# A change to a kernel

A Trainium2 kernel in Tile. Each change is traced through the code before it is run; then its result is given, and at the end why.

## The inputs

From the reference program:

~~~python
D_MODEL = 1024
BATCH = 1
SEQ = 1024
DEPTH = 1
PLE_DIM = 256
HEAD_DIM = 64
FOX_HEADS = 8
SB_HEADS = 8
FOX_WIDTH = FOX_HEADS * HEAD_DIM
SB_WIDTH = SB_HEADS * HEAD_DIM
D_FF = 2816
Q_BLOCK = 128
EPS = 1e-6
FORGET_BIAS_INIT = 2.0
IN_SIZES = (FOX_WIDTH, FOX_WIDTH, FOX_WIDTH, FOX_HEADS, SB_WIDTH, SB_WIDTH, SB_WIDTH, D_MODEL, D_MODEL)
IN_WIDTH = 3 * FOX_WIDTH + FOX_HEADS + 3 * SB_WIDTH + 2 * D_MODEL
kernel_name = "hybrid_fox_stickbreak_macaron_ple"
_drawn_inputs = setup_inputs
def setup_inputs(seed: int = 0) -> dict:
    key = jax.random.key(seed)
    ks = jax.random.split(key, 24)
    def w(k, shape, fan_in):
        return jax.random.normal(k, shape, jnp.float32) * (fan_in ** -0.5)
    def gain(k, shape):
        return 1.0 + 0.05 * jax.random.normal(k, shape, jnp.float32)
    L = DEPTH
    return {
        "x": jax.random.normal(ks[0], (BATCH, SEQ, D_MODEL), jnp.float32),
        "p": jax.random.normal(ks[1], (DEPTH, BATCH, SEQ, PLE_DIM), jnp.float32),
        "ffn1_norm": gain(ks[2], (L, D_MODEL)),
        "ffn1_w_gate": w(ks[3], (L, D_MODEL, D_FF), D_MODEL),
        "ffn1_w_up": w(ks[4], (L, D_MODEL, D_FF), D_MODEL),
        "ffn1_w_down": w(ks[5], (L, D_FF, D_MODEL), D_FF),
        "mix_norm": gain(ks[6], (L, D_MODEL)),
        "w_in": w(ks[7], (L, D_MODEL, IN_WIDTH), D_MODEL),
        "forget_bias": FORGET_BIAS_INIT + 0.1 * jax.random.normal(ks[8], (L, FOX_HEADS), jnp.float32),
        "q_norm": gain(ks[9], (L, HEAD_DIM)),
        "k_norm": gain(ks[10], (L, HEAD_DIM)),
        "w_branch_fox": w(ks[11], (L, FOX_WIDTH, D_MODEL), FOX_WIDTH),
        "w_branch_sb": w(ks[12], (L, SB_WIDTH, D_MODEL), SB_WIDTH),
        "w_out": w(ks[13], (L, D_MODEL, D_MODEL), D_MODEL),
        "ffn2_norm": gain(ks[14], (L, D_MODEL)),
        "ffn2_w_gate": w(ks[15], (L, D_MODEL, D_FF), D_MODEL),
        "ffn2_w_up": w(ks[16], (L, D_MODEL, D_FF), D_MODEL),
        "ffn2_w_down": w(ks[17], (L, D_FF, D_MODEL), D_FF),
        "ple_norm": gain(ks[18], (L, D_MODEL)),
        "w_ple_gate": w(ks[19], (L, D_MODEL, D_MODEL), D_MODEL),
        "w_ple_proj": w(ks[20], (L, PLE_DIM, D_MODEL), PLE_DIM),
    }
def setup_inputs(seed=0):
    import zlib
    import numpy as np
    out = dict(_drawn_inputs(seed))
    spreads = {}
    factors = {'ffn1_norm': 2.688,
     'forget_bias': 33.536,
     'q_norm': 7.221,
     'k_norm': 7.121,
     'ffn2_norm': 3.37,
     'ple_norm': 56.208}
    for name, (base, spread) in spreads.items():
        noise = np.random.default_rng([zlib.crc32(name.encode()), seed]).standard_normal(out[name].shape)
        drawn = base * np.exp(spread * noise) if base else spread * noise
        out[name] = __import__('jax').numpy.asarray(drawn.astype(out[name].dtype))
    for name, factor in factors.items():
        out[name] = (out[name] * factor).astype(out[name].dtype)
    return out
~~~

## The kernel

This version passes the check below. Parts that the changes do not touch are left out, as marked.

~~~python
from contextlib import ExitStack
from itertools import chain as seq, islice
import types
import concourse.bass as bass
import concourse.tile as tile
from concourse import mybir
from concourse._compat import with_exitstack
from concourse.masks import make_identity
F32 = mybir.dt.float32
F32R = mybir.dt.float32r
BF16 = mybir.dt.bfloat16
AF = mybir.ActivationFunctionType
# ... lines 13 to 15 left out
P = 128
S = 1024
D = 1024
FF = 2816
KD = D // P
# ... lines 21 to 27 left out
BUFS = {"X": 2, "H": 4, "RAW": 2, "WH": 3, "WL": 3, "T": 6, "GF": 2, "RN": 2,
        "Q": 2, "KH": 2, "KL": 2, "Y": 2, "PT": 4}
# ... lines 30 to 37 left out
):
    nc = tc.nc
    cp = ctx.enter_context(tc.tile_pool(name="const", bufs=1))
    st = ctx.enter_context(tc.tile_pool(name="stats", bufs=4))
    sb = ctx.enter_context(tc.tile_pool(name="sb", bufs=2))
    pp = ctx.enter_context(tc.tile_pool(name="pp", bufs=2, space=bass.MemoryType.PSUM))
    dp = ctx.enter_context(tc.tile_pool(name="dram", bufs=1, space=bass.MemoryType.DRAM))
# ... lines 45 to 48 left out
    def slot(tag, shape, dt=F32):
        pad = -shape[-1] % 16
        t = sb.tile([*shape[:-1], shape[-1] + pad], dt, tag=tag, bufs=BUFS[tag], name=nm(tag))
        return t[:, :, :shape[-1]] if pad else t
    def stat(shape, tag, bufs=4):
# ... lines 54 to 84 left out
    def split(hi, lo, src, eng_hi, eng_lo, ordered=False):
        a = nc.scalar.copy(hi, src) if eng_hi is nc.scalar else eng_hi.tensor_copy(hi, src)
        b = eng_lo.tensor_sub(lo, src, f(hi))
# ... lines 88 to 92 left out
    def wraw_load(pieces, nk, n, tag="RAW"):
        raw = slot(tag, [P, nk, n])
        c = 0
        for src in pieces:
            w = src.shape[-1]
            nc.sync.dma_start(raw[:, :, c:c + w], src)
# ... lines 99 to 107 left out
    def wlow(raw, hi, nk, n, tag, eng_lo=nc.gpsimd):
        lo = slot(tag, [P, nk, n], F32R)
        if nk == 1:
            parts = [(slice(None), slice(None), slice(i * n // 2, (i + 1) * n // 2)) for i in range(2)]
        else:
            parts = [(slice(None), slice(i * nk // 2, (i + 1) * nk // 2)) for i in range(2)]
        for part in parts:
            ins = eng_lo.tensor_sub(lo[part], raw[part], f(hi[part]))
# ... lines 116 to 134 left out
    pd = dp.tile([KD, P, S], F32, name="p_proj")
# ... lines 136 to 141 left out
    def norm_begin(X, i, half, q, tags=("Q", "Q", "KH", "KH")):
        return {"x": X, "g": gains[:, i, :], "half": half, "q": q, "tags": tags, "w": {}}
    def norm_sq(N, k, eng=nc.gpsimd):
# ... lines 145 to 153 left out
        add = lambda eng: eng.tensor_add(N["acc"], N["acc"], d)
        if eng is None:
            return lambda: add(nc.vector)
        add(eng)
# ... lines 158 to 184 left out
    def norm_low(N, k, eng=nc.vector):
        B = N["B"][k // 4]
        eng.tensor_sub(B[:, 1, k % 4, :], N["x"][:, k, :], f(B[:, 0, k % 4, :]))
    def rows_begin(X, gB):
        return {"rows": True, "x": X, "g": gB, "h": {}, "r": {}}
    def spread(gB):
        ones = slot("T", [1, P])
# ... lines 192 to 198 left out
    def busy(n):
        if not zero:
            zero.append(slot("T", [P, 512], BF16))
# ... lines 202 to 206 left out
    def rows_stat(N, t, tag, first=False):
# ... lines 208 to 214 left out
        else:
            nc.gpsimd.tensor_scalar(ss[:], ss[:], EPS, None, ALU.add)
# ... lines 217 to 224 left out
    def rows_high(N, t, new_bank):
        cs = slice(t * P, (t + 1) * P)
# ... lines 227 to 230 left out
    def rows_low(N, t):
        cs = slice(t * P, (t + 1) * P)
# ... lines 233 to 239 left out
    def load_res(X, src, half, b):
        nc.sync.dma_start(X[half][:, 4 * b:4 * b + 4, :], src[4 * b:4 * b + 4, :, half * 512:half * 512 + 512].rearrange("k p n -> p k n"))
# ... lines 242 to 264 left out
    def up_begin(N, X, gi, F, i):
# ... lines 266 to 270 left out
        elif i == 5:
            F.load(1)
    def up_step(N, X, dst, F, i, t):
# ... lines 274 to 276 left out
        elif i == 4:
# ... lines 278 to 282 left out
        elif i == 5:
            if t == 0:
                norm_sum(N[0], bank("pt"))
            elif t == 2:
# ... lines 287 to 291 left out
        elif i == 6:
# ... lines 293 to 302 left out
            if t == 3:
                for add in N[0].pop("adds"):
                    add()
    def up_first(N, F):
# ... lines 307 to 313 left out
        F.sums(1, nc.vector)
# ... lines 315 to 334 left out
    HOMES = {"12": ("T",) * 4, 3: "H", 5: "X", 6: "H", 7: ("T",) * 4, 4: "X"}
    UP_TAGS = {"raw": {0: ("GF", "RN"), 1: ("WH", "WH"), 2: ("RAW", "RAW"), 3: ("WH", "WH"), 4: ("KH", "KL")}, "sum": {1: "WH", 2: "KL", 3: "KL"}, "hl": ("WL", "WL", "WL", "KL") + ("PT",) * 4 + ("WL", "WL", "WL", "PT"), "B": HOMES}
    PR = ((0, 0, (0, 0)), (1, 1, (0, 0)), (4, 2, (0, 1)), (3, 3, (1, 1)), (6, 4, (0, 1)), (5, 5, (1, 1)), (2, 6, (1, 0)))
    def block_sums(out, g1, g2, tags, eng=nc.gpsimd):
        s12, s34 = (slot(t, [P, 2, 512]) for t in tags)
        eng.tensor_add(s12[:, 0, :], g1[:, 1, :], g2[:, 1, :])
        eng.tensor_sub(s12[:, 1, :], s12[:, 0, :], g1[:, 0, :])
        eng.tensor_sub(s34[:, 0, :], g1[:, 0, :], g1[:, 1, :])
        eng.tensor_sub(s34[:, 1, :], g2[:, 0, :], s12[:, 1, :])
# ... lines 344 to 346 left out
    def make_down(wdown, hid, chunks, scale, sum_tags):
# ... lines 348 to 354 left out
        def wd_block(c, k, dh, tags):
            out = []
            for (j0, j1), tag in zip(pairs(c), tags):
# ... lines 358 to 361 left out
        def wd_sub(o, a, b):
            for x_, y_, z_ in zip(o, a, b):
                nc.vector.tensor_sub(x_, y_, z_)
        def wd_sums(c, m):
            if m == 1:
                D_[c, "t1"] = [slot(sum_tags[0], [P, 2, 512])[:, 0:j1 - j0, :] for j0, j1 in pairs(c)]
                wd_sub(D_[c, "t1"], D_[c, 0, 1], D_[c, 0, 0])
            elif m == 2:
                D_[c, "t2"] = [slot(sum_tags[1], [P, 2, 512])[:, 0:j1 - j0, :] for j0, j1 in pairs(c)]
                wd_sub(D_[c, "t2"], D_[c, 1, 1], D_[c, "t1"])
            elif m == 3:
                wd_sub(D_[c, 0, 1], D_[c, 1, 1], D_[c, 0, 1])
            else:
                wd_sub(D_[c, 1, 0], D_[c, 1, 0], D_[c, "t2"])
        def load_hid(c, i, held=None):
            raw = A_[c, i] = []
            tags = (("GF", "RN"), ("KH", "KL"), ("Q", "Q"))[(7 * c + i) % 3]
            for (j0, j1), tag in zip(pairs(c), tags):
                if held is not None and j1 == chunks[c][1]:
                    j1 -= 1
                t = slot(tag, [P, 2, 512])[:, 0:j1 - j0, :]
                nc.sync.dma_start(t, hid[j0:j1, :, PR[i][0], :].rearrange("j p n -> p j n"))
                raw.append(t)
            if held is not None:
                raw.append(held)
        def operand(c, i, which, k, src):
            if (c, i) not in OP:
                OP[c, i] = slot("H", [P, 2, 4, 512], F32R), slot("H", [P, 2, 4, 512], F32R)
            o = OP[c, i][which]
            n = src.shape[1]
            split(o[:, 0, k:k + n, :], o[:, 1, k:k + n, :], src, nc.scalar, nc.vector)
            return k + n
        def prep(c, i):
            wt = D_[c, *((0, 0), (1, 0), ("t2",), ("t1",), (1, 1), (0, 1), (1, 0))[i]]
            for which, src in ((1, wt), (0, A_.pop((c, i), ()))):
                k = 0
                for s in src:
                    k = operand(c, i, which, k, s)
            if c + 1 < len(chunks):
                if i == 3:
                    wd_block(c + 1, 0, 0, ("WH", "WH"))
                    wd_block(c + 1, 1, 0, (("RAW", "RAW"), ("WL", "WL"))[(c + 1) % 2])
                elif i == 5:
                    wd_block(c + 1, 0, 1, ("T", "T"))
                    wd_block(c + 1, 1, 1, ("T", "T"))
        def product(c, i, X):
            g = 0 if i in (0, 2, 5, 6) else 1
            fresh = i in (0, 1, 3)
            if fresh:
                groups[g] = [bank(t) for t in (("sc", "sc", "sc", "av"), ("pt", "pf", "pt", "pf"))[g]]
            act, wt = OP.pop((c, i))
            nk = chunks[c][1] - chunks[c][0]
            half, d = PR[i][2]
            def matmuls(t):
                n = 0
                for a, b in ((0, 0), (0, 1), (1, 0)):
                    for k in range(nk):
                        pe(nc.tensor.matmul(groups[g][t][:], wt[:, b, k, t * P:(t + 1) * P], act[:, a, k, :], start=(fresh and n == 0), stop=(i in (6, 1, 4) and n == 3 * nk - 1), skip_group_check=True))
                        n += 1
            def evict(t):
                xs = X[half][:, d * 4 + t, :]
                if scale == 1.0:
                    nc.vector.tensor_add(xs, groups[g][t][:], xs)
                else:
                    nc.vector.scalar_tensor_tensor(xs, groups[g][t][:], scale, xs, ALU.mult, ALU.add)
            return matmuls, evict
        def sums(c, i):
            if c and i < 2 or i in (3, 4):
                wd_sums(c, (1, 2, None, 3, 4)[i])
        return types.SimpleNamespace(sums=sums, wd_block=wd_block, wd_sums=wd_sums, load_hid=load_hid, operand=operand, prep=prep, product=product, chunks=chunks)
    def up_order(nm_):
        seqn = [(2, 1), (1, 5), (2, 2), (1, 6), (1, 7), (2, 6), (2, 5), (1, 3), (2, 7), (1, 4)]
        for n in range(3, nm_ - 1):
            seqn += [(n, 1), (n - 1, 4), (n, 2), (n - 1, 3), (n, 6), (n, 5), (n, 7)]
        n = nm_ - 1
        return seqn + [(n, 1), (n - 1, 4), (n, 2), (n, 6), (n, 5), (n, 7), (n - 1, 3), (n, 3), (n, 4)]
    def make_up(N, src, nm_, tags, first_fn, first_done=None, over=None):
        B = {}
        W, hls, E = {}, {}, {}
        turns = {"hl": 0}
        def load(n):
            W[n] = {"r": [slot(t, [P, 4, 256]) for t in tags["raw"].get(n, (("WH", "WH"), ("KH", "KL"))[n % 2])]}
            for kh in range(2):
                nc.sync.dma_start(W[n]["r"][kh][:], src(n)[:, 4 * kh:4 * kh + 4, :])
# ... lines 446 to 454 stand in the diff
            ps = bank_of["plain", f_]
            i = 12 * parts[0]
            for kh in parts:
                hl, rb = hls[0, ((1, 2), (5, 4))[f_][kh]], B[("12", 3)[kh]] if half else N[0]["B"][kh]
                for a, b in ((0, 0), (1, 0), (0, 1)):
                    for k in range(4):
                        pe(nc.tensor.matmul(ps[:], hl[:, a, k, :], right(rb, b, k), start=(i == 0), stop=(i == 23)))
                        i += 1
            if i == 24 and out:
                silu(f_, half)
        def silu(f_, half):
            if 0 not in E:
                E[0] = [slot(t, [P, 2, 512]) for t in ("GF", "RN")]
# ... lines 468 to 479 stand in the diff
            if m == (2 if n == 3 else 1) and n > 2:
                sums(n, nc.vector if n == 3 else nc.gpsimd)
            k = turns["hl"]
            turns["hl"] += 1
            tag = tags["hl"][k] if k < len(tags["hl"]) else tags.get("cycle", ("WL", "WL", "WL", "Q", "Q", "PT"))[k % 6]
            hl = hls[n, m] = slot(tag, [P, 2, 4, P], F32R)
            split(hl[:, 0], hl[:, 1], part(n, m), nc.scalar, eng)
            if m == 2 and n > 2:
                last_sum(n)
            if m == 3:
                if n + 2 < nm_:
                    load(n + 2)
                elif over is not None:
                    over(n + 2 - nm_)
        bank_of = {}
        def product(n, m, cols=slice(0, 512)):
            key = (n, {1: "b", 6: "b", 7: "b", 4: "b", 2: "a", 5: "d", 3: "d"}[m])
            if m in (1, 2, 5):
                bank_of[key] = bank({"b": "sc", "a": "pt", "d": "pf"}[key[1]])
            ps = bank_of[key]
            first, final = m in (1, 2, 5), m in (4, 2, 3)
            hl = hls[n, m]
            if cols.stop == 512:
                del hls[n, m]
            i = 0
            for a, b in ((0, 0), (0, 1), (1, 0)):
                for k in range(4):
                    pe(nc.tensor.matmul(ps[:, cols], hl[:, a, k, :], right(B[m], b, k)[:, cols], start=(first and i == 0), stop=(final and i == 11), skip_group_check=True))
                    i += 1
            return ps
        def home(m):
            tag = tags["B"][m]
            if isinstance(tag, str):
                return slot(tag, [P, 2, 4, 512], F32R)
            return [slot(x_, [P, 2, 512], F32R) for x_ in tag]
        def right(t, b, k):
            if isinstance(t, list):
                return t[2 * b + k // 2][:, k % 2, :]
            return t[:, b, k, :]
        def rows():
            return "rows" in N[0]
        def cut(t, a, j):
            return t[:, a, :, j * P:(j + 1) * P] if rows() else t[:, a, j:j + 1, :]
        def pieces(m, a, j):
            t = B[m]
            if not isinstance(t, list):
                return [(slice(0, 4), cut(t, a, j))]
            if rows():
                return [(slice(2 * i, 2 * i + 2), t[2 * a + i][:, :, j * P:(j + 1) * P]) for i in range(2)]
            return [(slice(0, 1), t[2 * a + j // 2][:, j % 2:j % 2 + 1, :])]
        def high(m, j, src):
            for ks, hi in pieces(m, 0, j):
                nc.scalar.copy(hi, src[:, ks] if len(src.shape) == 3 and src.shape[1] > 1 else src)
        def low(m, j, src, eng=nc.vector):
            for (ks, hi), (_, lo) in zip(pieces(m, 0, j), pieces(m, 1, j)):
                eng.tensor_sub(lo, src[:, ks] if src.shape[1] > 1 else src, f(hi))
        C = {}
        def w(j, i):
            if rows():
                return C["w", j][:, i]
            norm_at(N[1], j)
            return N[1]["w"][j][:, i:i + 1, :]
        def h0(j, i):
            return N[0]["x"][:, 4 * i + j:4 * i + j + 1, :]
        def diff(j):
            if not rows():
                return h0(j, 0)
            if ("t1", j // 2) not in C:
                C["t1", j // 2] = slot(("RN", "GF")[j // 2], [P, 2, 4, P])
            return C["t1", j // 2][:, j % 2]
        def combo_a(j):
            if j == 0:
                B[1], B[2] = N[0]["B"]
                B[3] = home(3)
                B["12"] = home("12")
            if rows():
                C["w", j] = slot(tags["w"][j], [P, 2, 4, P])
                for i in range(2):
                    C["turn"] = C.get("turn", 0) + 1
                    nc.scalar.copy(w(j, i), turn(N[1]["h"][j], i, bank(("pf", "av", "pf", "sc", "pt", "av", "pt", "sc")[C["turn"] - 1])))
            else:
                norm_mul(N[1], j)
                norm_mul(N[1], j + 4)
            high("12", j, w(j, 0))
            high(3, j, w(j, 1))
        def combo_b(j, eng=None):
            if eng is not None:
                low("12", j, w(j, 0), eng)
            else:
                low(3, j, w(j, 1))
        def combo_t(j):
            if j == 0:
                B[5] = home(5)
            d = diff(j)
            if rows():
                nc.vector.tensor_sub(d, w(j, 0), f(cut(B[1], 0, j)))
                nc.vector.tensor_sub(d, d, f(cut(B[1], 1, j)))
            else:
                nc.vector.tensor_sub(d, w(j, 0), d)
            high(5, j, d)
        def combo_l(j):
            low(5, j, diff(j))
        def combo_u(j):
            nc.vector.tensor_sub(w(j, 0), w(j, 1), w(j, 0))
            nc.vector.tensor_sub(w(j, 1), w(j, 1), diff(j))
            if j == 0:
                B[6] = home(6)
            high(6, j, w(j, 1))
        def combo_s(j, m):
            if m == 6:
                low(6, j, w(j, 1))
                return
            if j == 0:
                B[7] = home(7)
            high(7, j, w(j, 0))
            low(7, j, w(j, 0))
        def combo_d(j):
            if rows():
                nc.vector.tensor_sub(w(j, 0), f(cut(B[2], 0, j)), w(j, 1))
                nc.vector.tensor_add(w(j, 0), w(j, 0), f(cut(B[2], 1, j)))
            else:
                nc.vector.tensor_sub(w(j, 0), h0(j, 1), w(j, 1))
        def combo_e(j):
            if j == 0:
                B[4] = home(4)
            high(4, j, w(j, 0))
# ... lines 606 to 626 stand in the diff
        wdown = wd[0].rearrange("(j k p) n -> k p j n", k=2, p=P)
        LA = 4
        nm_ = 2 * NF
        seqn = up_order(nm_)
        U = make_up(N, lambda n: wsrc[n % 2][:, :, n // 2 * 256:n // 2 * 256 + 256], nm_, tags, AF.Silu)
        E = U.E
        def evict(n, m, ps):
            up, j = n % 2, n // 2
            if m == 1:
                E[n] = [slot(t, [P, 2, 512]) for t in (("GF", "RN"), ("Y", "Y"))[up]]
            e1, e2 = E[n]
            if m == 1:
                nc.scalar.copy(e1[:, 0, :], ps[:])
            elif m == 6:
                nc.scalar.copy(e1[:, 1, :], ps[:])
            elif m == 7:
                nc.scalar.copy(e2[:, 1, :], ps[:])
                nc.vector.tensor_add(e2[:, 1, :], e2[:, 1, :], U.bank_of[n, "d"][:])
            elif m == 2:
                nc.vector.tensor_add(e1[:, 0, :], e1[:, 0, :], ps[:])
            elif m == 3:
                nc.vector.tensor_add(e1[:, 1, :], e1[:, 1, :], ps[:])
            if not up:
                if m == 7:
                    nc.scalar.activation(e2[:, 1, :], e2[:, 1, :], AF.Silu)
                elif m == 4:
                    nc.scalar.activation(e2[:, 0, :], ps[:], AF.Silu)
                elif m == 3:
                    nc.scalar.activation(e1[:], e1[:], AF.Silu)
                return
            g1, g2 = E[n - 1]
            if m == 7:
                nc.vector.tensor_mul(g2[:, 1, :], g2[:, 1, :], e2[:, 1, :])
            elif m == 4:
                nc.vector.tensor_mul(g2[:, 0, :], g2[:, 0, :], ps[:])
                nc.sync.dma_start(hid[j, :, 1:3, :], g2[:])
            elif m == 3:
                nc.vector.tensor_mul(g1[:], g1[:], e1[:])
                nc.sync.dma_start(hid[j, :, 0, :], g1[:, 0, :])
        def hidden_sums(n, tags):
            j = n // 2
            block_sums(hid[j], *E[n - 1], tags)
            del E[n], E[n - 1]
        down = make_down(wdown, hid, [(0, 4), (4, 7), (7, 11)], 0.5, ("Y", "PT"))
        manual[0] = True
        with tc.manual_schedule():
            U.evict = evict
            entry(U)
            for s, (n, m) in enumerate(seqn):
                evict(n, m, U.product(n, m))
                U.begin(s)
                if s + LA < len(seqn):
                    U.prep(*seqn[s + LA])
                if n % 2 and m == (4 if n == 1 else 3) and n < nm_ - 1:
                    hidden_sums(n, ("PT", "PT"))
                if s + LA < len(seqn):
                    if seqn[s + LA] == (nm_ - 2, 3):
                        down.wd_block(0, 0, 0, ("WH", "WH"))
                        down.load_hid(0, 0)
                if (n, m) == (nm_ - 1, 7):
                    down.wd_block(0, 1, 0, ("RAW", "RAW"))
                    down.load_hid(0, 1)
                    down.prep(0, 0)
                elif (n, m) == (nm_ - 1, 3):
                    down.wd_block(0, 0, 1, ("T", "T"))
                    down.wd_block(0, 1, 1, ("T", "T"))
            down.load_hid(0, 2)
            X = [slot("X", [P, KD, 512]) for _ in range(2)][::-1]
            def load_resid(half):
                for b in range(2):
                    load_res(X, resid, half, b)
            claim(X[1])
            load_resid(0)
            steps = [(c, i) for c in range(len(down.chunks)) for i in range(7)]
            for s, (c, i) in enumerate(steps):
                if s and s + 2 < len(steps):
                    down.load_hid(*steps[s + 2])
                if s != 1 and s + 1 < len(steps):
                    down.prep(*steps[s + 1])
                matmuls, evict_down = down.product(c, i, X)
                if s == 1:
                    load_resid(1)
                if s == 0:
# ... lines 710 to 713 left out
                    hidden_sums(nm_ - 1, ("KH", "KL"))
# ... lines 715 to 721 left out
                for t in range(4):
                    matmuls(t)
                    evict_down(t)
                    if t == 1 and s != 1 and s + 1 < len(steps):
                        down.sums(*steps[s + 1])
# ... lines 727 to 730 left out
    def wload_nat(w, cols, tags=(("WH", "WL"), ("WH", "WL")), eng_lo=nc.gpsimd):
        n = sum(b - a for a, b in cols)
        return [wload([kp(w)[:, 4 * kh:4 * kh + 4, a:b] for a, b in cols], 4, n, tags[kh], eng_lo) for kh in range(2)]
    ALT = (("T", "GF"), ("T", "RN"))
# ... lines 735 to 738 left out
    def mix_nat(cols, tags):
        n = sum(b - a for a, b in cols)
        return [wload([kp(win)[:, 4 * kh:4 * kh + 4, a:b] for a, b in cols], 4, n, tags[kh]) for kh in range(2)]
# ... lines 742 to 770 left out
    def v_units(col, extra, cell, new_bank=fill_bank):
        n = 256 + extra
        add_load(cell, lambda: mix_nat([(col, col + n)], NAT))
        def unit(t):
# ... lines 775 to 780 left out
            src = ps[:, :256].rearrange("p (h d) -> p h d", h=4)
            split(v2[:, t, :, 0:HD], v2[:, t, :, HD:P], src, nc.scalar, nc.vector)
# ... lines 783 to 785 left out
    def fox_qk_units(pair, cell, tags=NAT, sq_tag="PT", new_bank=fill_bank):
        add_load(cell, lambda: mix_nat([(FQ + pair * P, FQ + pair * P + P), (FK + pair * P, FK + pair * P + P)], tags))
        def unit(t):
# ... lines 789 to 796 left out
            src = ps[:, :256].rearrange("p (s h d) -> p s h d", s=2, h=2)
            sq = slot(sq_tag, [P, 256])
            nc.scalar.activation(sq[:].rearrange("p (h s d) -> p s h d", s=2, h=2), src, AF.Square)
            nc.scalar.copy(N[:, q].rearrange("p h s d -> p s h d"), src)
            nc.vector.reduce_sum(cell["ss"][half][:, q, :], sq[:].rearrange("p (g d) -> p g d", g=4), axis=AX.X)
            if q == 3:
                ss = cell["ss"][half][:].rearrange("p a b -> p (a b)")
                nc.vector.tensor_scalar(ss, ss, 1.0 / HD, EPS, ALU.mult, ALU.add)
# ... lines 805 to 808 left out
    def new_stacks():
        return slot("Q", [P, S], F32R), slot("KH", [P, S], F32R), slot("KL", [P, S], F32R)
    def fill_stacks(stacks, ps, cs, gain=None):
        Q, KH, KL = stacks
        a, b = slice(0, HD), slice(HD, P)
        if gain is None:
            nc.scalar.copy(KH[:, cs], ps[:])
            nc.vector.tensor_sub(KL[:, cs], ps[:], f(KH[:, cs]))
        else:
            nc.scalar.activation(KH[:, cs], ps[:], AF.Copy, scale=gain[:])
            nc.vector.scalar_tensor_tensor(KL[:, cs], ps[:], gain[:], f(KH[:, cs]), ALU.mult, ALU.subtract)
        for dst, src in ((Q[a, cs], KH[a, cs]), (Q[b, cs], KL[a, cs]), (KH[a, cs], KH[b, cs]), (KL[a, cs], KL[b, cs])):
            nc.sync.dma_start(f(dst), f(src))
    def fox_stack_units(cell, hh, out_cell, new_bank=fill_bank, pause=1.5):
        def unit(half):
            if half == 0:
                out_cell["st"] = new_stacks()
            cs = slice(half * 512, half * 512 + 512)
# ... lines 827 to 834 left out
    def sb_stack_units(head, out_cell):
        c0 = head * HD
        add_load(out_cell, lambda: wload([kp(win)[:, :, SQ + c0:SQ + c0 + HD], kp(win)[:, :, SK + c0:SK + c0 + HD]], KD, P))
        def unit(half):
# ... lines 839 to 843 left out
            fill_stacks(out_cell["st"], ps, slice(half * 512, half * 512 + 512))
# ... lines 845 to 858 left out
    def p_units(d, pT, new_bank):
        cell = {}
        add_load(cell, lambda: wload([kp(w_ple_proj[0])[:, :, d * 512:d * 512 + 512]], 2, 512))
        def fetch():
            weights(cell, 1)
            for k in range(2):
                pT[k] = slot("RAW", [P, S])
                nc.sync.dma_start(pT[k][:], p[0, 0, k * P:(k + 1) * P, :])
            return
            yield
# ... lines 869 to 874 left out
        def unit(t):
# ... lines 876 to 888 left out
            if half:
                nc.sync.dma_start(pd[4 * d + m], o[:].rearrange("p h n -> p (h n)"))
        units = [(6 * 0.216, unit(t)) for t in range(NT)]
        return [(0.0, fetch())] + [(0.0, operand(k)) for k in range(2)] + units if d == 0 else units
    def forget_logs(wk):
# ... lines 894 to 898 left out
        e, d, s, s2, acc = (wk[:, i, :] for i in range(5))
        nc.scalar.activation(e, y, AF.Abs)
        nc.scalar.activation(e, e, AF.Exp, scale=-1.0)
        nc.vector.tensor_scalar(d, e, 2.0, None, ALU.add)
        nc.vector.reciprocal(d, d)
        nc.vector.tensor_mul(s, e, d)
        nc.vector.tensor_mul(s2, s, s)
        nc.vector.tensor_scalar(acc, s2, 2.0 / 17, 2.0 / 15, ALU.mult, ALU.add)
        for i in range(6, -1, -1):
            nc.vector.tensor_mul(acc, acc, s2)
            nc.vector.tensor_scalar(acc, acc, 2.0 / (2 * i + 1), None, ALU.add)
# ... lines 910 to 940 left out
    pend, late = [], []
    def flush():
        while late:
            late.pop(0)()
    def scores(step, fill):
        step["pr"] = []
        Q, KH, KL = step["st"]["st"]
        fox = step["fox"]
        def row(i):
# ... lines 950 to 952 left out
            T = slot("T", [P, S])
            if fox:
# ... lines 955 to 957 left out
                nc.gpsimd.tensor_add(T[:, d0:n], fb[:, d0:n], mask_fox[:])
                nm_ = 0
            else:
                G = slot(("GF", "RN")[i % 2], [P, S])
            for a in range(na) if fox else range(na - 1, -1, -1):
                c0, c1 = a * w, (a + 1) * w
                ps = bank("sc")
                q = Q[:, i * P:(i + 1) * P]
                pe(nc.tensor.matmul(ps[:, :w], q, KH[:, c0:c1], start=True, stop=False))
                pe(nc.tensor.matmul(ps[:, :w], q, KL[:, c0:c1], start=False, stop=True))
                if fox:
                    for x0, x1, add in ((c0, min(c1, d0), fb), (max(c0, d0), c1, T)):
                        if x0 < x1:
                            nc.vector.tensor_tensor_reduce(T[:, x0:x1], add[:, x0:x1], ps[:, x0 - c0:x1 - c0], -1.0, m[:, nm_ - 1:nm_] if nm_ else 3e38, ALU.add, ALU.min, m[:, nm_:nm_ + 1])
                            nm_ += 1
                else:
                    nc.scalar.activation(G[:, c0:c1], ps[:, :w], AF.Sigmoid, scale=-(HD ** -0.5))
                    nc.scalar.activation(T[:, c0:c1], ps[:, :w], AF.Sigmoid, scale=HD ** -0.5)
            if fox:
                nc.scalar.activation(T[:, :n], T[:, :n], AF.Exp, bias=m[:, nm_ - 1:nm_], scale=-1.0, accum_out=l[:])
                nc.vector.reciprocal(l[:], l[:])
                nc.gpsimd.tensor_mul(T[:, :n], T[:, :n], l[:].broadcast_to([P, n]))
            else:
                nc.gpsimd.affine_select(T[:, d0:n], T[:, d0:n], [[-1, P]], ALU.is_ge, 0.0, base=-1, channel_multiplier=1)
                def part(kp, T=T, G=G, n=n, d0=d0):
                    c0 = kp * 256
                    c1 = min(c0 + 256, n)
                    z0 = max(c0, 1)
                    if c1 == n:
                        z1 = max(d0, 1)
                        g = G[:, z1:n][:, ::-1]
                        scan(g, g, mask_sb[:, z1 - d0:P][:, ::-1], 1.0, ALU.mult, ALU.max)
                        if z0 < d0:
                            g = G[:, z0:d0][:, ::-1]
                            scan(g, g, g, G[:, d0:d0 + 1], ALU.mult, ALU.bypass)
                        c1 = n - 1
                    else:
                        g = G[:, z0:c1][:, ::-1]
                        scan(g, g, g, G[:, c1:c1 + 1], ALU.mult, ALU.bypass)
                    nc.gpsimd.tensor_mul(T[:, c0:c1], T[:, c0:c1], G[:, c0 + 1:c1 + 1])
                pend.extend((step["id"], -kp, lambda kp=kp, part=part: part(kp)) for kp in range(step["c"], -1, -1))
                pend.sort(key=lambda e: e[:2])
            step["pr"].append(T)
# ... lines 1001 to 1007 left out
    def apply(step, fill):
# ... lines 1009 to 1070 left out
        def add():
# ... lines 1072 to 1074 left out
            if hh == 1 and c % 2 and not step["last"]:
                cs = slice(c // 2 * 512, c // 2 * 512 + 512)
# ... lines 1077 to 1084 left out
        late.append(add)
# ... lines 1086 to 1088 left out
    def mix_start():
        mx["v"], mx["qk"] = {}, {}
        mx["u1"] = v_units(FV + 256, NH, mx["v"], wide_bank)
        tags = (("T", "Y"), ("T", "Y"))
        mx["u2"] = fox_qk_units(FOX_PAIRS[0], mx["qk"], tags, "KH", wide_bank)
        q0 = FOX_PAIRS[0] * P
        pieces = [[kp(win)[:, 4 * kh:4 * kh + 4, a:a + n] for a, n in cols] for cols in (((FV + 256, 256 + NH),), ((FQ + q0, P), (FK + q0, P))) for kh in range(2)]
# ... lines 1096 to 1099 left out
        def load_qk(i):
            if i == 0:
                raws["qk"] = [wraw_load(pieces[2 + kh], 4, 256, ("KH", "KL")[kh]) for kh in range(2)]
        cycle = ("WL", "WL", "WL", "Q", "Q", "PT")
        hl = ["WL", "WL", "WL", "KL"] + ["PT"] * 4 + ["WL", "WL", "WL", "PT"]
        hl += [cycle[k % 6] for k in range(12, 7 * NG - 6)] + ["WL", "WH", "WH", "Q"]
        tags_g = {"raw": UP_TAGS["raw"], "sum": UP_TAGS["sum"], "hl": hl,
                  "B": {"12": "H", 3: "H", 5: "X", 6: ("T",) * 4, 7: ("T", "T", "Y", "Y"), 4: "X"}}
        F = make_up(N, lambda n: kp(win)[:, :, GFOX + n * 256:GFOX + n * 256 + 256], NG, tags_g, AF.Sigmoid, gate_out, load_qk)
        E = F.E
        def evict(n, m, ps):
# ... lines 1111 to 1115 left out
            elif m == 6:
                nc.scalar.copy(e1[:, 1, :], ps[:])
            elif m == 7:
# ... lines 1119 to 1121 left out
            elif m == 2:
                nc.vector.tensor_add(e1[:, 0, :], e1[:, 0, :], ps[:])
            elif m == 3:
# ... lines 1125 to 1127 left out
            elif m == 4:
# ... lines 1129 to 1135 left out
        def end():
# ... lines 1137 to 1139 left out
            for s, (n, m) in enumerate(seqn):
# ... lines 1141 to 1146 left out
                elif s == L - 5:
                    mx["v"]["w"] = [wsplit(raws["v"][kh], 4, 256 + NH, ("T", "WL")) for kh in range(2)]
                elif s == L - 2:
# ... lines 1150 to 1157 left out
    def attention():
# ... lines 1159 to 1184 left out
        sums = forget_logs(wk)
        run_all(p0[:1] + u2)
        forget_sums(sums)
# ... lines 1188 to 1223 left out
        for h in range(16):
# ... lines 1225 to 1243 left out
            for c in range(4):
# ... lines 1245 to 1249 left out
                rows = scores(step, take)
                turns = apply(prev.pop(0), take) if len(prev) == 2 else iter(())
                next(rows)
                run(islice(turns, (1, 2, 1, 1)[c]))
                run(rows)
# ... lines 1255 to 1263 left out
        for half in range(2):
            cs = slice(half * 512, half * 512 + 512)
# ... lines 1266 to 1288 left out
    def fox_branch_units():
# ... lines 1290 to 1292 left out
        def unit(m, half):
            if half == 0:
                A.append(slot(("Q", "KH", "KL", "Y", "GF")[m], [P, S]))
# ... lines 1296 to 1302 left out
    def first_entry(F):
        X = [slot("X", [P, 4, D]) for _ in range(2)]
# ... lines 1305 to 1356 left out
        F.sums(1, nc.vector)
# ... lines 1358 to 1388 left out
    tags = {"raw": {1: ("KH", "KL")}, "sum": {}, "w": ("Q", "Q", "KH", "KL"), "hl": ("WL", "WL", "WL", "WH") + ("PT",) * 4 + ("WL", "WL", "WL", "PT"), "B": {"12": "X", 3: ("T",) * 4, 5: "H", 6: "H", 7: "X", 4: "X"}}
# ... lines 1390 to 1393 left out
    nc.vector.tensor_scalar(gqk[0:HD, :], gqk[0:HD, :], HD ** -0.5, None, ALU.mult)
    attention()
    od = dp.tile([4, P, 7, 512], F32, name="branch_sums")
    xm = dp.tile([KD, P, S], F32, name="x_mix")
    xe = dp.tile([KD, P, S], F32, name="x_end")
    for m in range(5, KD):
        w = wload([kp(w_branch_fox[0])[:, :, m * P:(m + 1) * P]], 4, P)
        A.append(slot(("RN", "Q", "KH")[m - 5], [P, S]))
        for half in range(2):
            ps = bank(("sc", "sc", "sc", "pf", "pt", "pf")[2 * (m - 5) + half])
            run(branch_steps(ps, 0, m, half, w))
            gated(A[m][:, half * 512:half * 512 + 512], ps, 0, m, half)
    oproj = make_down(w_out[0].rearrange("(j k p) n -> k p j n", k=2, p=P), od, [(0, 4)], 1.0, ("WH", "PT"))
    Xm = [slot("X", [P, KD, 512]) for _ in range(2)][::-1]
    gs = {}
    def load_gate(m):
        gs[m] = slot(("T", "T", "T", "T", "KL", "Q", "T", "T")[m], [P, 2, 512])
        nc.sync.dma_start(gs[m][:], gd[KD + m].rearrange("p (h n) -> p h n", h=2))
        if KD + m in raw_gates:
            nc.scalar.activation(gs[m][:], gs[m][:], AF.Sigmoid)
    load_gate(0)
    w = wload([kp(w_branch_sb[0])[:, :, 0:P]], 4, P)
    for m in range(KD):
        nw = None
        if m + 1 < KD:
            load_gate(m + 1)
            nw = wload([kp(w_branch_sb[0])[:, :, (m + 1) * P:(m + 2) * P]], 4, P)
        if 1 < m < 6:
            load_res(Xm, xd, *((1, 1), (1, 0), (0, 0), (0, 1))[m - 2])
        if m == 4:
            oproj.wd_block(0, 0, 0, ("Y", "Y"))
        elif m == 6:
            oproj.prep(0, 0)
        elif m == 7:
            oproj.wd_block(0, 1, 0, ("RAW", "RAW"))
        g = gs[m]
        for half in range(2):
            ps = ps1()
            run(branch_steps(ps, 1, m, half, w))
            nc.vector.tensor_mul(g[:, half, :], g[:, half, :], ps[:])
            nc.vector.tensor_add(g[:, half, :], g[:, half, :], A[m][:, half * 512:half * 512 + 512])
            if m % 2 == 0 and half == 0:
                oproj.operand(0, 0, 0, m // 2, g[:, 0:1, :])
        if m % 2 and m < KD - 1:
            nc.sync.dma_start(od[m // 2, :, 1:3, :], g[:])
            block_sums(od[m // 2], gs[m - 1], g, ("PT", "PT"))
        w = nw
    N = []
    def second_entry(F):
        oproj.wd_block(0, 0, 1, ("T", "T"))
        oproj.load_hid(0, 1, gs[7][:, 0:1, :])
        nc.sync.dma_start(od[3, :, 2, :], gs[7][:, 1, :])
        oproj.prep(0, 1)
        oproj.wd_block(0, 1, 1, ("WL", "WL"))
        s12 = block_sums(od[3], gs[6], gs[7], ("PT", "PT"), nc.vector)
        oproj.load_hid(0, 2, s12[:, 1:2, :])
        for i in range(7):
            if 0 < i < 5:
                oproj.load_hid(0, i + 2)
            if 1 < i < 6:
                oproj.prep(0, i + 1)
            matmuls, evict = oproj.product(0, i, Xm)
            if i == 0:
                for t in range(4):
                    matmuls(t)
                oproj.wd_sums(0, 1)
                oproj.wd_sums(0, 2)
                oproj.prep(0, 2)
                for t in range(4):
                    evict(t)
                continue
            up_begin(N, Xm, 1, F, i)
            for t in range(4):
                matmuls(t)
                evict(t)
                if t == 1 and 1 < i < 6:
                    oproj.sums(0, i + 1)
                up_step(N, Xm, xm, F, i, t)
        up_first(N, F)
    def ple_start():
# ... lines 1474 to 1491 stand in the diff
        def evict(n, m, ps):
            if m == 1:
                E[n] = [slot(t, [P, 2, 512]) for t in (("Y", "Y") if n == 2 else ("GF", "RN"))]
            e1, e2 = E[n]
            if m == 1:
                nc.scalar.copy(e1[:, 0, :], ps[:])
            elif m == 6:
                nc.scalar.copy(e1[:, 1, :], ps[:])
            elif m == 7:
                nc.scalar.copy(e2[:, 1, :], ps[:])
                nc.vector.tensor_add(e2[:, 1, :], e2[:, 1, :], F.bank_of[n, "d"][:])
                nc.scalar.activation(e2[:, 1, :], e2[:, 1, :], AF.Sigmoid)
            elif m == 2:
                nc.vector.tensor_add(e1[:, 0, :], e1[:, 0, :], ps[:])
                if n == 3:
                    nc.scalar.activation(e1[:, 0, :], e1[:, 0, :], AF.Sigmoid)
            elif m == 3:
                nc.vector.tensor_add(e1[:, 1, :], e1[:, 1, :], ps[:])
                hs = h1 if n == 3 else slice(0, 2)
                nc.scalar.activation(e1[:, hs], e1[:, hs], AF.Sigmoid)
            elif m == 4:
# ... lines 1513 to 1527 stand in the diff
                evict(n, m, F.product(n, m))
                F.begin(s)
                if s + 4 < len(seqn):
                    F.prep(*seqn[s + 4])
                for fn, *args in AT.get(s, ()):
                    fn(*args)
            for cols in (slice(0, 256), slice(256, 512)):
                ps = F.product(3, 4, cols)
                nc.scalar.activation(E[3][1][:, 0, cols], ps[:, cols], AF.Sigmoid)
                finish(3, 1, h0, cols, False)
        return types.SimpleNamespace(begin=begin, step=lambda i, t: up_step(N, Xs, xe, F, i, t), end=end)
    ffn(N, ffn2_w_gate, ffn2_w_up, ffn2_w_down, xm, ad[1], UP_TAGS, second_entry, ple_start())
_INS = ["x", "x_rows", "p", "ffn1_norm", "ffn1_w_gate", "ffn1_w_up", "ffn1_w_down", "mix_norm", "w_in",
        "forget_bias", "q_norm", "k_norm", "w_branch_fox", "w_branch_sb", "w_out", "ffn2_norm",
        "ffn2_w_gate", "ffn2_w_up", "ffn2_w_down", "ple_norm", "w_ple_gate", "w_ple_proj"]
_OUTS = [((1, 1024, 1024), "float32")]
def kernel(**inputs):
    import numpy as _np
    import concourse.bacc as _bacc
    import concourse.tile as _tile
    from concourse import mybir as _mybir
    from concourse.bass_utils import run_bass_kernel_spmd as _run
    nc = _bacc.Bacc("TRN2", target_bir_lowering=False, num_devices=1, dynamic_dma_scratch_size=1024)
    arrays, args = {}, []
    for name in _INS:
        a = inputs[name.split("_rows")[0]]
        if name in ("x", "p"):
            a = _np.swapaxes(a, -1, -2)
        elif name in ("mix_norm", "ffn2_norm", "ple_norm"):
            a = _np.swapaxes(_np.reshape(a, (1, KD, P)), 1, 2)
        a = _np.ascontiguousarray(a)
        arrays[f"in_{name}_dram"] = a
        args.append(nc.dram_tensor(f"in_{name}_dram", a.shape, _mybir.dt.from_np(a.dtype), kind="ExternalInput").ap())
    for i, (shape, dtype) in enumerate(_OUTS):
        dt = _mybir.dt.from_np(_np.dtype(dtype))
        args.append(nc.dram_tensor(f"out_{i}_dram", shape, dt, kind="ExternalOutput").ap())
    with _tile.TileContext(nc) as tc:
        tile_hybrid_decoder_layer(tc, *args)
    r = _run(nc, [arrays], core_ids=[0])
    got = tuple(r.results[0][f"out_{i}_dram"] for i in range(len(_OUTS)))
    return _np.ascontiguousarray(_np.swapaxes(got[0], 1, 2))
~~~

## The check

Each version is built for the chip and then run in the instruction-level simulator with its race detector on. The run must end, and the outputs must be finite and agree with the reference within bounds. A version can fail by a data race, a semaphore race, a deadlock, NaN or inf, wrong values, a read of memory that it has not written, or a refusal by the build. The simulator fills memory that was never written with NaN and refuses most reads of bytes that still belong to an earlier tile. Tile gives a tile its slot at its first write; tiles of one tag take their slots in the order in which the code first writes them, while other ready work may be reordered; a deadlock over slots is found when the kernel is built. The race detector takes semaphore waits and drains, with what follows from them, as order. Queue order serves between TensorE's matmuls and transposes, except in the row-tile case below; on another engine it does not order a compute instruction's write after an earlier compute instruction's read, whatever the distance. It also counts as data races, when nothing orders them, two engines on one PSUM bank and 32-partition quadrant, reads included; two matmuls from different row tiles of one tiling mode into one bank and quadrant; and two Pool instructions in which different Q7 cores both read or both write the same 16 partitions, the cores being counted from each operand's start partition. A wait on an engine's compute instruction covers its earlier compute instructions. Most reads of SBUF or PSUM bytes last written under another tensor's name are refused, padding included.

## Change 1, to the kernel above

~~~diff
--- before.py
+++ after.py
@@ -446,9 +446,9 @@
         def part(n, m):
             r = W[n]["r"]
             one, two = slice(0, P), slice(P, 256)
-            if m in (6, 7):
-                return W[n]["s"][:, 7 - m]
-            return {1: r[0][:, :, one], 5: r[0][:, :, two], 2: r[1][:, :, one], 3: r[1][:, :, one], 4: r[1][:, :, two]}[m]
+            if m == 6 or m == 5 and "s" in W[n]:
+                return W[n]["s"][:, m - 5]
+            return {1: r[0][:, :, one], 5: r[0][:, :, two], 7: r[0][:, :, two], 2: r[1][:, :, one], 3: r[1][:, :, one], 4: r[1][:, :, two]}[m]
         def plain(f_, half, parts=(0, 1), out=True):
             if parts[0] == 0:
                 bank_of["plain", f_] = bank(("pt", "pf")[f_])
@@ -468,12 +468,15 @@
             nc.scalar.activation(E[0][f_][:, half, :], bank_of.pop(("plain", f_))[:], first_fn)
             if first_done is not None and half:
                 first_done(0, f_, E[0][f_])
-        def sums(n, eng=nc.gpsimd):
+        def sums(n, eng=nc.gpsimd, split_=False):
+            a21 = part(n, 5)
             W[n]["s"] = slot(tags["sum"].get(n, "RAW"), [P, 2, 4, P])
-            a11, a21, a22, s3, s2 = part(n, 1), part(n, 5), part(n, 4), part(n, 7), part(n, 6)
-            eng.tensor_sub(s3, a11, a21)
-            eng.tensor_add(a21, a21, a22)
-            eng.tensor_sub(s2, a21, a11)
+            eng.tensor_add(part(n, 5), a21, part(n, 4))
+            eng.tensor_sub(part(n, 6), part(n, 5), part(n, 1))
+            if not split_:
+                third_sum(n, eng)
+        def third_sum(n, eng):
+            eng.tensor_sub(part(n, 7), part(n, 1), part(n, 7))
         def last_sum(n, eng=nc.gpsimd):
             eng.tensor_sub(part(n, 2), part(n, 2), part(n, 6))
         def prep(n, m, eng=nc.vector):
@@ -606,21 +609,20 @@
             low(4, j, w(j, 0))
         def begin(s):
             if s == 0:
+                sums(2, nc.vector, True)
                 for q in range(4):
                     combo_s(q, 7)
-            elif s == 1:
-                sums(2, nc.vector)
             elif s == 2:
                 last_sum(1, nc.vector)
+            elif s == 3:
+                third_sum(2, nc.vector)
+            elif s == 7:
                 last_sum(2, nc.vector)
-            if rows():
-                if 1 < s < 6:
-                    combo_d(s - 2)
-            elif 0 < s < 3:
-                combo_d(2 * s - 2)
-                combo_d(2 * s - 1)
-            if 2 < s < 7:
-                combo_e(s - 3)
+            for j in range(4):
+                if s == (j + 2 if rows() else 2 + j // 2):
+                    combo_d(j)
+            if 3 < s < 8:
+                combo_e(s - 4)
         return types.SimpleNamespace(a=combo_a, b=combo_b, t=combo_t, l=combo_l, u=combo_u, s=combo_s, load=load, prep=prep, sums=sums, last_sum=last_sum, plain=plain, silu=silu, product=product, begin=begin, E=E, B=B, bank_of=bank_of)
     def ffn(N, wg, wu, wd, resid, hid, tags, entry, tail):
         wsrc = [kp(w[0]) for w in (wg, wu)]
@@ -1474,18 +1476,18 @@
         N, Xs, T = [], [], {}
         tags_p = {"raw": UP_TAGS["raw"], "sum": UP_TAGS["sum"], "hl": UP_TAGS["hl"], "cycle": ("WL", "WL", "WL", "PT", "PT", "PT"),
                   "B": {"12": "H", 3: "H", 5: "X", 6: ("T",) * 4, 7: "H", 4: "X"}}
-        def fetch(n, i, *tags):
-            r = T[n, i] = [slot(tag, [P, 2, 512]) for tag in tags]
-            for t, src in zip(r, (pd, xe)):
-                nc.sync.dma_start(t[:], src[2 * n + i].rearrange("p (h n) -> p h n", h=2))
+        def fetch(n, i, tag, x=False):
+            t = T[(n, i, "x") if x else (n, i)] = slot(tag, [P, 2, 512])
+            nc.sync.dma_start(t[:], (xe if x else pd)[2 * n + i].rearrange("p (h n) -> p h n", h=2))
         def finish(n, i, h=slice(0, 2), cols=slice(0, 512), add_in_dma=True):
             e = E[n][i][:, h, cols]
-            nc.vector.tensor_mul(e, e, T[n, i][0][:, h, cols])
+            nc.vector.tensor_mul(e, e, T[n, i][:, h, cols])
+            queue = nc.gpsimd if add_in_dma else nc.sync
             if add_in_dma:
-                nc.gpsimd.dma_start(e, xe[2 * n + i].rearrange("p (h n) -> p h n", h=2)[:, h, cols], accum_op=ALU.add)
+                queue.dma_start(e, xe[2 * n + i].rearrange("p (h n) -> p h n", h=2)[:, h, cols], accum_op=ALU.add)
             else:
-                nc.vector.tensor_add(e, e, T[n, i][1][:, h, cols])
-            nc.sync.dma_start(out[0, (2 * n + i) * P:(2 * n + i + 1) * P, :].rearrange("p (h n) -> p h n", h=2)[:, h, cols], e)
+                nc.vector.tensor_add(e, e, T[n, i, "x"][:, h, cols])
+            queue.dma_start(out[0, (2 * n + i) * P:(2 * n + i + 1) * P, :].rearrange("p (h n) -> p h n", h=2)[:, h, cols], e)
         F = make_up(N, lambda n: kp(w_ple_gate[0])[:, :, n * 256:n * 256 + 256], 4, tags_p, AF.Sigmoid)
         E = F.E
         h0, h1 = slice(0, 1), slice(1, 2)
@@ -1513,15 +1515,16 @@
                 nc.scalar.activation(e2[:, 0, :], ps[:], AF.Sigmoid)
         F.evict = evict
         late = (slice(0, 512), False)
-        AT = {4: [(fetch, 0, 1, "Q"), (finish, 0, 0)], 6: [(finish, 0, 1), (fetch, 1, 0, "KH"), (fetch, 1, 1, "KH")], 8: [(fetch, 2, 1, "T")],
-              9: [(finish, 1, 0)], 10: [(fetch, 3, 0, "Q", "Q")], 11: [(finish, 1, 1), (fetch, 2, 0, "KH", "KH")], 12: [(fetch, 3, 1, "T", "T")],
-              13: [(finish, 2, 1)], 14: [(finish, 3, 0, h0)], 16: [(finish, 3, 1, h1, *late)], 17: [(finish, 2, 0, slice(0, 2), *late), (finish, 3, 0, h1, *late)]}
+        AT = {4: [(finish, 0, 0)], 5: [(fetch, 2, 1, "T")], 6: [(finish, 0, 1), (fetch, 1, 0, "Q"), (fetch, 1, 1, "Q"), (fetch, 3, 0, "KH"), (fetch, 3, 0, "KH", True)],
+              7: [(fetch, 3, 1, "T")], 9: [(finish, 1, 0)], 10: [(fetch, 3, 1, "Q", True)], 11: [(finish, 1, 1)], 12: [(fetch, 2, 0, "Q")],
+              13: [(finish, 2, 1)], 14: [(finish, 3, 0, h0), (fetch, 2, 0, "T", True)], 16: [(finish, 3, 1, h1, *late)], 17: [(finish, 2, 0, slice(0, 2), *late), (finish, 3, 0, h1, *late)]}
         def begin(i, X):
             if not Xs:
                 Xs.extend(X)
             up_begin(N, X, 2, F, i)
         def end():
             fetch(0, 0, "T")
+            fetch(0, 1, "T")
             up_first(N, F)
             seqn = up_order(4)
             for s, (n, m) in enumerate(seqn[:-1]):
~~~

### Trace

1. The hunks in order.
 - `part`: index 5 becomes `s[:, 0]` once `"s"` exists, 6 becomes `s[:, 1]`, and 7 becomes `r[0][:, :, two]`.
 - `sums`: writes a21+a22 into the sum tile, and splits off `third_sum`, which works in place in the raw tile.
 - `begin`: `sums(2)` moves to s=0, `third_sum(2)` is at s=3, `last_sum(2)` at s=7, `combo_d` for non-rows at s=2,3, and `combo_e` at s=4..7.
 - `fetch`/`finish`: one tile per call, `pd` under `T[n, i]` and `xe` under `T[n, i, "x"]`. Output DMAs that follow an accumulating DMA go on gpsimd.
 - `AT`/`end`: new schedule over tags Q, KH and T, with an extra `fetch(0, 1, "T")`.

2. The algebra of `sums`. `a21 = part(n, 5)` runs before `W[n]["s"]` is set, so it is `r[0]` two. Then s0 = a21+a22, s1 = s0−a11, and `third_sum` gives a11−a21 in `r[0]` two. The old code gave s3 = a11−a21, a21 += a22, s2 = a21−a11. The three values match, all [P,4,128]. Does `n=0` change? `plain` uses products 1, 2, 5 and 4 of `hls[0, ...]`, no visible call makes `sums(0)`, so its 5 stays raw a21.

3. Is any part prepared before its sum? For nm_ large, seqn is (2,1),(1,5),(2,2),(1,6),(1,7),(2,6),(2,5),(1,3),(2,7),(1,4),(3,1),(2,4),(3,2),(2,3),(3,6),(3,5),(3,7). `prep` at s takes index s+4, after `begin(s)`. So (2,6) is prepared at s=1 and (2,5) at s=2, both after the s=0 sums. (2,7) is prepared at s=4, after `third_sum` at s=3. (2,3) is prepared at s=9 (s=12 in the ple order), after `last_sum(2)` at s=7. For n=3 the sums come in `prep(3,2)`, ahead of (3,6), (3,5) and (3,7). Later n do it in `prep(n,1)`. Every operand is written before its read.

4. Does `third_sum` overwrite a21 under an unfinished read? The reader is the `tensor_add` that makes s0. The next subtract reads s0 and so must wait for that add's completion; `third_sum` follows on the same engine. The pending-read question closes through that wait. Its output and in1 are the same access pattern, elementwise, so the overlap is exact. On Pool all operands start at partition 0, so each core stays on its own 16 partitions.

5. Lifetimes of raw and sum tiles. `r[0]` now lives until `prep(n,7)`, while `load(n+2)` is issued in `prep(n,3)`. For n=1, (1,7) is prepared at s=0 and `load(3)` comes at s=3. For n=2, (2,7) is at s=4 and `load(4)` at s=9. For a middle n=6, (6,7) precedes (6,3) in seqn. The sum tile now ends sooner, at `prep(n,5)` or `last_sum(n)`. With UP_TAGS, sum2 takes KL from s=0 and is released after s=7; sum3 takes KL at s=8 and raw4 KL at s=9: two slots, enough. In the first FFN the sums use RAW: s1 until s=2, s2 from s=0 to s=7, s3 at s=8, at most two. Does sums(2) at s=0 stall Vector on raw2? Indices 0 and 2 of seqn, (2,1) and (2,2), lie ahead of the loop's lookahead and already need raw2 loaded.

6. `combo_d` and `combo_e`. Non-rows: d(0), d(1) at s=2, d(2), d(3) at s=3, e(0) at s=4. `combo_d` overwrites w(j,0), last read in `combo_s(j,7)` at s=0. `home(4)` wants an X slot; the last `h0` read of N[0]'s X is d(3) at s=3, before e(0). Rows: d(j) at s=j+2, e(j) at s=j+4. The first product with m=4 is (1,4) at s=9, while e(3) is at s=7. B[4] is complete in time.

7. Fetch keys in the ple phase, where seqn ends (3,1)10, (2,4)11, (3,2)12, (3,6)13, (3,5)14, (3,7)15, (2,3)16, (3,3)17, (3,4) last. Plain keys: (0,0),(0,1) in `end`; (2,1) at 5; (1,0),(1,1),(3,0) at 6; (3,1) at 7; (2,0) at 12. "x" keys: (3,0) at 6, (3,1) at 10, (2,0) at 14. The finishes that pass False are (3,1) at 16 and at the tail, (2,0) and (3,0) at 17; each has its "x" key. Each other finish has its plain key. E readiness also holds: (1,1) at 11 after (1,4) at 9, (2,1) at 13 after (2,4) at 11, (2,0) at 17 after (2,3) at 16.

8. Slots of these tags. T has six: B[6] takes four, (0,0) and (0,1) the other two. (2,1) at s=5 follows finish(0,0) at 4; (3,1) at s=7 follows finish(0,1) at 6; (2,0,"x") at 14 follows finish(2,1) at 13. Q: w(0), w(1) end at e(0), e(1), s=4 and 5; (1,0),(1,1) come at 6; (3,1,"x") at 10 follows finish(1,0) at 9; (2,0) at 12 follows finish(1,1) at 11. No cycle tag is Q here, since `cycle` uses WL and PT.

9. KH: two fetches at s=6, but w(3) is read by e(3) at s=7. Is this a deadlock? The second KH fetch waits on the sync queue for a Scalar copy and a Vector subtract issued later. Those need w(3,0), computed at s=3, and B[4], allocated at s=4; neither depends on a DMA behind that fetch. Raw 3 was already requested at s=3, ahead in the sync queue. The wait therefore ends at s=7. The old line at s=12, two T tiles with one of their slots released at s=13, shows the same forward wait being buildable.

10. The gpsimd output DMA. `queue.dma_start(e, xe..., accum_op=ALU.add)` then an output DMA reading e, both from gpsimd. The Trainium skill's DMA page says that two DMAs on one queue are not ordered and that the second must wait on the first's completion semaphore. Both name the same tile e, so the dependency tracker records a read after write and places that wait. Pool is legal for accumulate and plain copies in float32. Could the blocked Pool queue close a cycle? `last_sum(3)` at s=8 sits behind the output of (0,1), whose inputs are E[0], a T fetch issued in `end` and `xe`; none of them needs `last_sum(3)`.

11. Left-out lines: `up_first`, the norm helpers and mix's loop are not printed, so temporary T tiles there cannot be counted. With `fetch(0, 1, "T")` this leaves no spare T beside B[6]; a temporary with its reader ahead of B[6] would only delay.

12. No printed line gives a stale read, a missing key or a cycle. The riskiest new access is the second KH fetch at s=6, closed by `combo_e(s - 4)` at s=7 needing nothing behind that fetch in the sync queue. Next is the accumulate followed by the store of the same e, closed by the tracked dependency on that tile. The forecast is a pass.

Verdict before the run: it passes the check (chance of passing: 81 in 100).

### Result

The version passed the check. It also gave the right result on a Trainium2 chip.

## Why change 1 passed

A near version deadlocked:

~~~text
DeadlockException: Deadlock detected!
Tile X_636_5161 (needed by I-5162, InstTensorCopy from kernel.py::535) is waiting for a slot of tag 'X' of pool 'sb' (bufs=2); all of that tag's slots are held by X_431_3339, X_613_4980.
If the tiles on a line above must be live at the same time, raise bufs= for their tag or give some of them another tag.
  line 1566, in kernel: with _tile.TileContext(nc) as tc:
~~~

From that version to this one:

~~~diff
--- before.py
+++ after.py
@@ -619,8 +619,9 @@
             elif s == 7:
                 last_sum(2, nc.vector)
-            if 1 < s < 6:
-                combo_d(s - 2)
-            if 2 < s < 7:
-                combo_e(s - 3)
+            for j in range(4):
+                if s == (j + 2 if rows() else 2 + j // 2):
+                    combo_d(j)
+            if 3 < s < 8:
+                combo_e(s - 4)
         return types.SimpleNamespace(a=combo_a, b=combo_b, t=combo_t, l=combo_l, u=combo_u, s=combo_s, load=load, prep=prep, sums=sums, last_sum=last_sum, plain=plain, silu=silu, product=product, begin=begin, E=E, B=B, bank_of=bank_of)
     def ffn(N, wg, wu, wd, resid, hid, tags, entry, tail):
~~~

The easiest break is over tag `X`, `bufs=2`, in the phases that are not rows. There `combo_d` reads N[0]'s X through `h0(j, 1)`, and `combo_e(0)` calls `home(4)`, whose tag is `"X"`. `B[5]` is also an `X` tile and stays in use by every later `product(n, 5)`. So `B[4]` can get its slot only from N[0]'s X, after its last read.

Here non-rows runs `combo_d(0)` and `combo_d(1)` at s=2, `combo_d(2)` and `combo_d(3)` at s=3. `combo_e(s - 4)` first writes `B[4]` at s=4, after every `h0` read.

The near version spread `combo_d(s - 2)` over s=2 to 5 and started `combo_e(s - 3)` at s=3. Its `high(4, 0, ...)` wanted an `X` slot while `combo_d(2)` and `combo_d(3)`, still to be issued, needed N[0]'s X. The message fits: a copy needs `X_636_5161` while `X_431_3339` and `X_613_4980` hold both slots. That these are N[0]'s X and `B[5]` is likely; the message does not name them. The kernel before the change was protected by `combo_d(2 * s - 2)` and its partner, done at s=1 and 2, ahead of `combo_e(0)` at s=3. The deciding rule, two slots per `X` tag, is in the code and the message.

The trace in hindsight. The forecast was right. Step 6 decided it: "the last `h0` read of N[0]'s X is d(3) at s=3, before e(0)" is the very order whose loss deadlocked the near version. Step 12 then ranked the KH fetch first, though step 6 held the tighter place. One claim is false: step 5 says that the sum tile now ends sooner. That holds for n of 3 and up; for n=1 it still ends at `last_sum(1)`, s=2, and for n=2 it ends later, at `last_sum(2)`, s=7, where the old code ended it at the preparation of (2,7), s=4. The slot counts that follow it use the right times. The `seqn` indices, lookahead positions, fetch keys and the T, Q and KH slot turns recount as stated. The build and pass settle the forward wait of step 9 and the Pool queue question of step 10 for this schedule. Step 11 rested on left-out lines, the temporary T tiles; the build settles that they fit.

To carry over. When a change moves the first write of a tile that shares a full tag with an older tile, list the older tile's remaining reads in code order and check that each is issued before that write or, as with the second KH fetch of step 9, does not wait for it, directly or behind it in a queue. Do so separately for each branch such as `rows()`.
